# A change to a kernel

A Trainium2 kernel in raw Bass. Each change is traced through the code before it is run; then its result is given, and at the end why.

## The inputs

From the reference program:

~~~python
D_MODEL = 1024
BATCH = 1
SEQ = 512
DEPTH = 2
N_MIXERS = 2
N_Q_HEADS = 16
N_KV_HEADS = 2
HEAD_DIM = 64
QKV_DIM = (N_Q_HEADS + 2 * N_KV_HEADS) * HEAD_DIM
WINDOW = 128
ATTN_BLOCK = 128
N_REL_BUCKETS = 32
REL_MAX_DISTANCE = 128
CONV_DIM = D_MODEL
CONV_WIDTH = 3
N_GROUPS = 4
EXPERTS_PER_GROUP = 8
N_EXPERTS = N_GROUPS * EXPERTS_PER_GROUP
TOP_K_IN_GROUP = 2
EXPERT_FF = 512
MOE_BLOCK = 128
RMS_EPS = 1e-5
N_ATTN_LAYERS = (DEPTH + 1) // 2
N_CONV_LAYERS = DEPTH // 2
kernel_name = "hybrid_swa_shortconv_hmoe"
_drawn_inputs = setup_inputs
def setup_inputs(seed: int = 0) -> dict:
    key = jax.random.key(seed)
    ks = jax.random.split(key, 24)
    f32 = jnp.float32
    nrm = lambda k, shape, s: (jax.random.normal(k, shape, f32) * s)
    D = D_MODEL
    return {
        "x": nrm(ks[0], (BATCH, SEQ, D), 1.0),
        "norm_mix": 1.0 + nrm(ks[1], (DEPTH, D), 0.02),
        "norm_ffn": 1.0 + nrm(ks[2], (DEPTH, D), 0.02),
        "final_norm": 1.0 + nrm(ks[3], (D,), 0.02),
        "rel_bias": nrm(ks[4], (N_REL_BUCKETS, N_Q_HEADS), 0.5),
        "attn_w_qkv": nrm(ks[5], (N_ATTN_LAYERS, D, QKV_DIM), D ** -0.5),
        "attn_b_qkv": nrm(ks[6], (N_ATTN_LAYERS, QKV_DIM), 0.02),
        "attn_w_o": nrm(ks[7], (N_ATTN_LAYERS, N_Q_HEADS * HEAD_DIM, D), (N_Q_HEADS * HEAD_DIM) ** -0.5),
        "attn_b_o": nrm(ks[8], (N_ATTN_LAYERS, D), 0.02),
        "attn_sinks": nrm(ks[9], (N_ATTN_LAYERS, N_Q_HEADS), 1.0),
        "conv_w_in": nrm(ks[10], (N_CONV_LAYERS, D, 3 * CONV_DIM), D ** -0.5),
        "conv_w": nrm(ks[11], (N_CONV_LAYERS, CONV_WIDTH, CONV_DIM), CONV_WIDTH ** -0.5),
        "conv_w_out": nrm(ks[12], (N_CONV_LAYERS, CONV_DIM, D), CONV_DIM ** -0.5),
        "moe_w_group": nrm(ks[13], (DEPTH, D, N_GROUPS), D ** -0.5),
        "moe_b_group": nrm(ks[14], (DEPTH, N_GROUPS), 0.01),
        "moe_w_expert": nrm(ks[15], (DEPTH, D, N_EXPERTS), D ** -0.5),
        "moe_b_expert": nrm(ks[16], (DEPTH, N_EXPERTS), 0.01),
        "moe_w_gate_up": nrm(ks[17], (DEPTH, N_EXPERTS, D, 2 * EXPERT_FF), D ** -0.5),
        "moe_w_down": nrm(ks[18], (DEPTH, N_EXPERTS, EXPERT_FF, D), EXPERT_FF ** -0.5),
    }
def setup_inputs(seed=0):
    import zlib
    import numpy as np
    out = dict(_drawn_inputs(seed))
    spreads = {}
    factors = {}
    for name, (base, spread) in spreads.items():
        noise = np.random.default_rng([zlib.crc32(name.encode()), seed]).standard_normal(out[name].shape)
        drawn = base * np.exp(spread * noise) if base else spread * noise
        out[name] = __import__('jax').numpy.asarray(drawn.astype(out[name].dtype))
    for name, factor in factors.items():
        out[name] = (out[name] * factor).astype(out[name].dtype)
    return out
~~~

## The kernel

This version passes the check below. Parts that the changes do not touch are left out, as marked.

~~~python
from contextlib import ExitStack
import concourse.bass as bass
from concourse import mybir
P = 128
F32R = mybir.dt.float32r
F32 = mybir.dt.float32
I32 = mybir.dt.int32
U32 = mybir.dt.uint32
ALU = mybir.AluOpType
ACT = mybir.ActivationFunctionType
X = mybir.AxisListType.X
BLOCK = 64
BIG_SLOTS = 2
SMALL_SLOTS = 2
RMS_EPS = 1e-5
MASKED = -1e30
# ... lines 17 to 23 stand in the diff
    import numpy as np
    exact = BUCKETS // 2
    d = np.arange(WINDOW)
# ... lines 27 to 30 left out
def build_trunk(nc, x, norm_mix, norm_ffn, final_norm, rel_bias, w_qkv, b_qkv, w_o, b_o, sinks,
                w_in, conv_w, w_out, w_group, b_group, w_expert, b_expert, w_gate_up, w_down, out):
    _, T, D = x.shape
    TT, DT = T // P, D // P
    L, E = w_gate_up.shape[0], w_gate_up.shape[1]
    FF = w_down.shape[2]
    FT = FF // P
    NG = w_group.shape[2]
    EG = E // NG
    H = sinks.shape[1]
    HD = 64
    KV = (w_qkv.shape[2] - H * HD) // (2 * HD)
    HG = H // KV
    GP = 8
    NR = GP + E
    ROUNDS = T // BLOCK
    HALF = D // 2
    PAIRS = E // 2
    LAST_CUTS = 4
    NONE = 2 * T
    with ExitStack() as ctx:
        def sb(name, shape, dt=F32):
            return ctx.enter_context(nc.sbuf_tensor(name, shape, dt))
        def sem(name):
            return ctx.enter_context(nc.semaphore(name))
        ctx.enter_context(nc.allow_non_contiguous_dma(reason="small parameters, once"))
        shared = {"big": [P, BIG_SLOTS, DT, D],
                  "small": [P, SMALL_SLOTS, FT, D],
                  "xr": [P, TT, D],
                  "xt": [P, DT, T],
                  "arena": [P, ARENA]}
        with ExitStack() as first:
            plain = {k: first.enter_context(nc.sbuf_tensor(k, shape, F32)) for k, shape in shared.items()}
        rounded = {k: sb(k + "_parts", shape, F32R) for k, shape in shared.items()}
        big, small, xr, xt, arena = (plain[k] for k in shared)
        h = sb("h", [P, TT, D])
        gain = sb("gain", [P, D])
        ident = sb("ident", [P, P])
        upper = sb("upper", [P, P])
        ones = sb("ones", [P, P])
        iota = sb("iota", [P, BLOCK])
        base = sb("base", [P, TT])
        wr = sb("wr", [P, DT, NR])
        br = sb("br", [P, NR])
        eps = sb("eps", [P, 1])
        warm = sb("warm", [P, 1])
        ss = sb("ss", [P, TT])
        rstd = sb("rstd", [P, TT])
        rank = sb("rank", [P, TT, E])
# ... lines 80 to 92 stand in the diff
                    n *= s
                a = arena[:, self.at:self.at + n]
                self.at += n
                assert self.at <= ARENA, self.at
# ... lines 97 to 101 left out
        cut = Carve()
        bias = cut(KV, HG, 2 * P)
        scores = cut(2, HG, 2 * P)
        probsT = cut(HG, 2, P)
        bo = cut(D)
        keys = cut(KV, T)
        values = cut(TT, KV * HD)
        bq = cut(DT + 2)
        bk = bq[:, DT:DT + 1]
        bv = bq[:, DT + 1:DT + 2]
        sink = cut(KV, HG)
        peak = cut(3, HG)
        sums = cut(3, HG)
        sink_e = cut(3, HG)
        rden = cut(3, HG)
        valuesT = probsT.rearrange("p a b c -> p (a b c)")[:, 0:T]
        early_small = scores.rearrange("p a b c -> p (a b c)")
        toe = early_small[:, 0:3 * P]
# ... lines 120 to 126 stand in the diff
        def parts(a):
            return bass.AP(tensor=rounded[a.tensor.name], offset=a.offset, ap=[list(x) for x in a.ap])
# ... lines 129 to 152 stand in the diff
        x_in = [sem(f"x_in{t}") for t in range(TT)]
        rows_done = sem("rows_done")
        consts_ready = sem("consts_ready")
# ... lines 156 to 160 left out
        dve_step = sem("dve_step")
# ... lines 162 to 179 left out
        squares = sem("squares")
# ... lines 181 to 185 left out
        xt_ps = sem("xt_ps")
# ... lines 187 to 209 left out
        oT_ready = sem("oT_ready")
        mix_ps = sem("mix_ps")
        mix_used = sem("mix_used")
# ... lines 213 to 232 stand in the diff
                self.hid_ready = sem(f"hid_ready_{tag}")
                self.turned = sem(f"turned_{tag}")
                self.hidT_ready = sem(f"hidT_ready_{tag}")
                self.down_done = sem(f"down_done_{tag}")
                self.row_ready = [sem(f"row_ready{j}_{tag}") for j in range(2)]
                self.scattered = [sem(f"scattered{j}_{tag}") for j in range(2)]
        main = [Stage(f"m{l}") for l in range(L)]
        over = [Stage(f"o{l}") for l in range(L)]
# ... lines 241 to 243 left out
        QC = D // QUARTERS
        BIG_EXPERT = [2, 2 + E + QUARTERS + 1]
        BIG_CONV = 2 + E
# ... lines 247 to 251 left out
        def down_slot(odd, j):
            return (late.rearrange("p a b c -> p (a b) c"), xt[:].rearrange("p (a b) c -> p a (b c)", a=FT))[j] \
# ... lines 254 to 270 left out
        CONV_W = DT * 3 * P
# ... lines 272 to 276 left out
        def out_weights(k):
            at = 2 * CONV_W + k * D if k < 2 else (k - 2) * D
# ... lines 279 to 284 left out
        def _(sp):
            def load_big(n, src, dst):
                sp.dma_start(dst, src).then_inc(big_in[big_slot(n)], 16)
            def load_experts_over(l):
                sp.wait_ge(route_ready, l + 1)
                most = sp.value_load(fullest[0:1, 0:1], min_val=0, max_val=T)
                with sp.If(most > BLOCK):
                    with sp.Fori(1, ROUNDS) as r:
                        with sp.If(most > r * BLOCK):
                            with sp.Fori(0, PAIRS) as i:
                                sp.wait_ge(over[l].selected, r * PAIRS + i + (1 - PAIRS))
# ... lines 296 to 301 left out
                            sp.wait_ge(over[l].down_done, r * E)
# ... lines 303 to 354 left out
            sp.dma_start(sink_row, sinks[0:1, :].to_broadcast([P, H])).then_inc(attn_in, 16)
            load_big(0, w_qkv[0, :, 0:H * HD].rearrange("(k p) n -> p k n", p=P), big[:, 0])
            sp.dma_start(bo, b_o[0:1, :].to_broadcast([P, D])).then_inc(bo_in, 16)
# ... lines 358 to 368 left out
            sp.dma_start(br[:, 0:NG], b_group[0:1, :].to_broadcast([P, NG])).then_inc(router_in[0], 16)
            sp.dma_start(br[:, GP:NR], b_expert[0:1, :].to_broadcast([P, E])).then_inc(router_in[0], 16)
            load_experts(0, [(pT_ps, 4 * TT * KV), (mix_ps, 2 * TT)], [(mix_ps, 2 * TT), (mix_ps, 2 * TT)])
            load_experts_over(0)
            for q in range(QUARTERS):
# ... lines 374 to 378 left out
                if q < BIG_SLOTS:
                    sp.wait_ge(main[0].gu_done, E - BIG_SLOTS + q + 1)
# ... lines 381 to 392 left out
            for t in range(TT):
                sp.wait_ge(xr_ready, 4 * TT + t + 1)
                sp.dma_start(out[0, t * P:(t + 1) * P, :], xr[:, t, :]).then_inc(out_done, 16)
            sp.wait_ge(out_done, 16 * TT)
        @block.gpsimd
        def _(pool):
            nc.gpsimd.memset(eps[:], RMS_EPS).then_inc(eps_ready, 1)
            nc.gpsimd.memset(ident[:], 0.0).then_inc(pool_step, 1)
# ... lines 401 to 414 left out
            for v in range(2):
                cols = slice(v * KV * HD, (v + 1) * KV * HD)
                nc.gpsimd.tensor_copy(parts(high[:, :, cols]), w[:, :, cols]).then_inc(kv_high, 1)
                pool.wait_ge(kv_high, v + 1)
                nc.gpsimd.tensor_tensor(parts(w[:, :, cols]), w[:, :, cols], parts(high[:, :, cols]), ALU.subtract)\
# ... lines 420 to 426 left out
            for k in range(DT):
                w, high = mix_weights(k)
                nc.gpsimd.tensor_copy(parts(high), w).then_inc(wo_high, 1)
                pool.wait_ge(wo_high, k + 1)
                nc.gpsimd.tensor_tensor(parts(w), w, parts(high), ALU.subtract).then_inc(wo_split, 1)
            def scatter(S, l, j, i):
                pool.wait_ge(S.row_ready[j], i + 1)
                pool.sem_inc(pool_mark, 1)
                nc.gpsimd.indirect_dma_start(
                    out=rows_dram[l], out_offset=bass.IndirectOffsetOnAxis(ap=where[:, j:j + 1], axis=0),
                    in_=y_rows[:, j, :], in_offset=None,
# ... lines 438 to 443 stand in the diff
                pool.wait_ge(route_ready, l + 1)
                most = pool.value_load(fullest[0:1, 0:1], min_val=0, max_val=T)
                with pool.If(most > BLOCK):
                    with pool.Fori(1, ROUNDS) as r:
                        with pool.If(most > r * BLOCK):
                            with pool.Fori(0, PAIRS) as i:
                                for j in range(2):
                                    scatter(over[l], l, j, r * PAIRS + i - PAIRS)
                                for j in range(2):
                                    pool.wait_ge(over[l].scattered[j], (r * PAIRS + i + (1 - PAIRS)) * 16)
# ... lines 454 to 463 left out
        def _(act):
            def load_gain(i):
                src = [norm_mix[0:1, :], norm_ffn[0:1, :], norm_mix[1:2, :], norm_ffn[1:2, :],
                       final_norm.rearrange("(a d) -> a d", a=1)][i]
                act.dma_start(gain[:], src.to_broadcast([P, D])).then_inc(gain_in, 16)
            def load_router(l):
                act.dma_start(wr[:, :, 0:NG], w_group[l].rearrange("(p k) n -> p k n", p=P)).then_inc(router_in[l], 16)
                act.dma_start(wr[:, :, GP:NR], w_expert[l].rearrange("(p k) n -> p k n", p=P)).then_inc(router_in[l], 16)
                act.dma_start(br[:, 0:NG], b_group[l:l + 1, :].to_broadcast([P, NG])).then_inc(router_in[l], 16)
                act.dma_start(br[:, GP:NR], b_expert[l:l + 1, :].to_broadcast([P, E])).then_inc(router_in[l], 16)
            def root(i, t):
                if i == 0:
                    act.wait_ge(x_in[t], 16)
                elif i % 2 == 1:
# ... lines 478 to 484 stand in the diff
                nc.scalar.activation(rstd[:, t:t + 1], ss[:, t:t + 1], ACT.Sqrt,
                                     bias=eps[:], scale=1.0 / D).then_inc(root_ready, 1)
            def take_turned(i, t):
                if i in (0, 2):
                    if i == 2 and t == 0:
                        act.wait_ge(h_ready, 2)
                    for half in range(2):
                        act.wait_ge(xt_ps, 8 * i + 2 * t + half + 1)
                        nc.scalar.activation(parts(xt[:, 4 * half:4 * half + 4, t * P:(t + 1) * P]),
                                             ps[(2 * t + half) % 4][:].rearrange("p (a b) -> p a b", b=P), ACT.Copy)\
                            .then_inc(xt_high, 1)
                    return
# ... lines 497 to 502 stand in the diff
                    if t >= 1 and i < 4:
                        take_turned(i, t - 1)
# ... lines 505 to 510 stand in the diff
            act.wait_ge(eps_ready, 1)
            nc.scalar.activation(warm[:], eps[:], ACT.Sqrt)
            def split_high(w, high):
                nc.scalar.activation(parts(high), w, ACT.Copy).then_inc(w_high, 1)
# ... lines 515 to 521 left out
            nc.scalar.activation(keys[HD:P, 0, :], keys[0:HD, 0, :], ACT.Copy)
            nc.scalar.activation(keys[0:HD, 1, :], keys[HD:P, 1, :], ACT.Copy).then_inc(keys_ready, 1)
            def att_exp(u):
# ... lines 525 to 528 left out
                for k in range(HG):
                    nc.scalar.activation(unit_scores[b][:, k, 0:hi], unit_scores[b][:, k, 0:hi], ACT.Exp,
                                         bias=peak[:, b, k:k + 1], accum_out=sums[:, b, k:k + 1])\
                        .then_inc(probs_ready, 1)
            def att_scale(u):
# ... lines 534 to 536 left out
                for k in range(HG // 2, HG):
                    nc.scalar.activation(unit_scores[b][:, k, 0:hi], unit_scores[b][:, k, 0:hi], ACT.Copy,
                                         scale=rden[:, b, k:k + 1]).then_inc(scaled_act, 1)
            def att_turn(u):
                for f in range(4):
                    act.wait_ge(pT_ps, 4 * u + f + 1)
                    nc.scalar.activation(probsT[:, 2 * f:2 * f + 2],
                                         turned_bank(u, f)[:].rearrange("p (a c q) -> p a c q", a=2, c=2),
                                         ACT.Copy).then_inc(pT_ready, 1)
            def att_take_out(u):
                n, g = u // KV, u % KV
                act.wait_ge(o_ps, u + 1)
                nc.scalar.activation(parts(xt[:, 4 * g:4 * g + 4, n * P:(n + 1) * P]),
                                     ps[6][:].rearrange("p (a b) -> p a b", b=P), ACT.Copy).then_inc(oT_high, 1)
# ... lines 551 to 559 left out
            att_take_out(U - 1)
            def router(l):
                act.wait_ge(shift_ready, 2 * l + 1)
# ... lines 563 to 574 stand in the diff
            def take_hidden(S, n, j):
                act.wait_ge(S.turned, n + 1)
                nc.scalar.activation(hidT[:, j], ps[4 + j][:, 0:FT * BLOCK].rearrange("p (a b) -> p a b", a=FT),
                                     ACT.Copy).then_inc(S.hidT_ready, 1)
# ... lines 579 to 590 stand in the diff
                pair(S, PAIRS - 1, last=True)
                act.wait_ge(route_ready, l + 1)
                most = act.value_load(fullest[0:1, 0:1], min_val=0, max_val=T)
                with act.If(most > BLOCK):
                    with act.Fori(1, ROUNDS) as r:
# ... lines 596 to 601 stand in the diff
                            act.nop()
                        act.nop()
                    act.nop()
                with act.Else():
                    act.nop()
# ... lines 607 to 612 stand in the diff
                    act.wait_ge(conv_in[q % 2], 16 * 3 * (q // 2 + 1))
                if j >= 2:
                    act.wait_ge(gates_ps, j - 1)
# ... lines 616 to 628 left out
            for j in range(DT):
# ... lines 630 to 632 left out
                nc.scalar.activation(c_gate[:, j % 2, :], ps[3 * (j % 2) + 1][:], ACT.Copy).then_inc(c_ready, 1)
# ... lines 634 to 637 left out
                    split_out(range(5))
                if j == DT - 1:
                    split_out(range(5, DT))
# ... lines 641 to 646 stand in the diff
            def turn_tile(i, t):
                pe.wait_ge(xr_ready, TT * i + t + 1)
                for half in range(2):
# ... lines 650 to 652 left out
                    for a in range(4):
                        d = half * 4 + a
                        mm = nc.tensor.transpose(ps[f % 4][:, a * P:(a + 1) * P],
                                                 xr[:, t, d * P:(d + 1) * P], ident[:])
                    mm.then_inc(xt_ps, 1)
# ... lines 658 to 663 left out
            def split_product(bank, left, left_low, right, right_low, start, stop):
                for a, b in ((left, right), (left, right_low), (left_low, right)):
                    mm = nc.tensor.matmul(bank, parts(a), parts(b), start=start and a is left and b is right,
                                          stop=stop and a is left_low)
                return mm
# ... lines 669 to 671 left out
            nc.tensor.transpose(ps[6][0:H, 0:BUCKETS], rel[0:BUCKETS, :], ident[0:BUCKETS, 0:BUCKETS])
# ... lines 673 to 676 left out
            for v in range(2):
                pe.wait_ge(kv_split, v + 1)
                cols = slice(v * KV * HD, (v + 1) * KV * HD)
                for k in range(DT):
                    mm = split_product(ps[4 + v][:], high[:, k, cols], w[:, k, cols], xt[:, k, :], xt_low[:, k],
                                       k == 0, k == DT - 1)
                mm.then_inc(qk_ps, 1)
            for j in range(DT):
# ... lines 685 to 687 left out
                for k in range(DT):
                    mm = split_product(ps[4 + j % 2][:], high[:, k, :], w[:, k, :], xt[:, k, :], xt_low[:, k],
                                       k == 0, k == DT - 1)
                mm.then_inc(qk_ps, 1)
                if j == 1:
                    for t in range(TT):
                        mm = nc.tensor.transpose(ps[7][:, t * P:(t + 1) * P], valuesT[:, t * P:(t + 1) * P], ident[:])
                    mm.then_inc(values_ps, 1)
            U = TT * KV
            def att_scores(u):
                n, g = u // KV, u % KV
                hi = 1 if n == 0 else 2
                for hh in range(HG):
# ... lines 701 to 706 left out
                    mm = nc.tensor.matmul(ps[bank][:, col:col + hi * P],
# ... lines 708 to 710 left out
                    if hh % 4 == 3:
                        mm.then_inc(score_ps, 1)
            def att_turn(u):
                n = u // KV
                for f in range(4):
# ... lines 716 to 721 left out
                    for a in range(2):
                        for c in range(2):
                            if n == 0 and c == 1:
                                continue
                            mm = nc.tensor.transpose(turned_bank(u, f)[:, (2 * a + c) * P:(2 * a + c + 1) * P],
                                                     unit_scores[u % 3][:, 2 * f + a, c * P:(c + 1) * P], ident[:])
                    mm.then_inc(pT_ps, 1)
            def att_out(u):
# ... lines 730 to 733 left out
                last = 0 if n == 0 else 1
                for c in range(last + 1):
                    for half in range(2):
                        mm = nc.tensor.matmul(ps[6][half * HD:(half + 1) * HD, :],
# ... lines 738 to 740 left out
                mm.then_inc(o_ps, 1)
# ... lines 742 to 751 left out
            def logits(l, t):
# ... lines 753 to 756 left out
                for d in range(DT):
                    mm = nc.tensor.matmul(ps[4][:, t * NR:(t + 1) * NR], xt[:, d, t * P:(t + 1) * P], wr[:, d, :],
                                          start=(d == 0), stop=(d == DT - 1))
                mm.then_inc(logits_ps, 1)
            def project(first, i, product):
                for t in range(TT):
                    for ks in ([range(5), range(5, DT)] if t == 0 else [range(DT)]):
                        for half in range(2):
# ... lines 765 to 767 left out
                            for k in ks:
                                mm = product(ps[6 + f % 2][:], t, half, k)
                            if k == DT - 1:
                                mm.then_inc(mix_ps, 1)
# ... lines 772 to 778 left out
            def attention_product(bank, t, half, k):
# ... lines 780 to 782 left out
                cols = slice(half * HALF, (half + 1) * HALF)
# ... lines 784 to 787 left out
            def router(l):
                pe.wait_ge(mask_ready, l + 1)
                ranks = ps[5][:, 0:TT * E].rearrange("p (t e) -> p t e", e=E)
                nc.tensor.matmul(ranks[:, 0:TT], upper[:], rt[:, :, 224:256], start=True, stop=False)
                for t in range(TT - 1):
                    mm = nc.tensor.matmul(ranks[:, t + 1:TT], ones[:],
                                          rt[:, t:t + 1, 224:256].to_broadcast([P, TT - 1 - t, E]),
                                          start=False, stop=(t == TT - 2))
# ... lines 796 to 811 stand in the diff
                    if cuts and k % (DT // LAST_CUTS) == 0:
                        pe.wait_ge(cuts[k * LAST_CUTS // DT], 16)
                    for half in range(2):
                        mm = nc.tensor.matmul(ps[2 + j][half * BLOCK:(half + 1) * BLOCK, :],
                                              xg[:, k, j * BLOCK:(j + 1) * BLOCK], w[:, k, half * FF:(half + 1) * FF],
                                              start=(k == 0), stop=(k == DT - 1))
                mm.then_inc(S.gu_done, 1)
            def turn_hidden(S, n, j):
                pe.wait_ge(S.hid_ready, n + 1)
                pe.sem_inc(pe_mark, 1)
                for k in range(FT):
                    mm = nc.tensor.transpose(ps[4 + j][:, k * BLOCK:(k + 1) * BLOCK],
                                             hid[BLOCK:P, j, k * P:(k + 1) * P], ident[BLOCK:P, BLOCK:P])
                mm.then_inc(S.turned, 1)
            def down(S, n, j, w):
                pe.wait_ge(S.hidT_ready, n + 1)
                for k in range(FT):
                    for half in range(2):
                        mm = nc.tensor.matmul(ps[6 + j][half * BLOCK:(half + 1) * BLOCK, :], hidT[:, j, k, :],
                                              w[:, k, half * HALF:(half + 1) * HALF],
                                              start=(k == 0), stop=(k == FT - 1))
                mm.then_inc(S.down_done, 1)
# ... lines 834 to 844 stand in the diff
                def finish(m, odd, j):
                    down_loaded(pe, l, m, odd, j)
                    down(S, (m * 2 + odd) * 2 + j, j, down_slot(odd, j))
                def pair(m, odd):
                    i = m * 2 + odd
                    up(i, 0)
# ... lines 851 to 859 stand in the diff
                    pair(m, 1)
                    pair(m + 1, 0)
# ... lines 862 to 867 left out
                pe.wait_ge(route_ready, l + 1)
                most = pe.value_load(fullest[0:1, 0:1], min_val=0, max_val=T)
                with pe.If(most > BLOCK):
                    with pe.Fori(1, ROUNDS) as r:
# ... lines 872 to 879 stand in the diff
                                    gate_up(over[l], j, big[:, j])
                                for j in range(2):
                                    turn_hidden(over[l], q * 2 + j, j)
                                    down(over[l], q * 2 + j, j, small[:, j])
# ... lines 884 to 892 left out
            for j in range(DT):
# ... lines 894 to 897 left out
                for g in range(3):
                    for k in range(DT):
                        mm = split_product(ps[3 * (j % 2) + g][:], high[:, 3 * k + g, :], w[:, 3 * k + g, :],
                                           xt[:, k, :], xt_low[:, k], k == 0, k == DT - 1)
                mm.then_inc(gates_ps, 1)
# ... lines 903 to 915 left out
        def _(dve):
            steps = [0]
            V = nc.vector
            def step(ins):
                ins.then_inc(dve_step, 1)
                steps[0] += 1
                dve.wait_ge(dve_step, steps[0])
# ... lines 923 to 933 left out
            def take_turned(i, t):
# ... lines 935 to 942 left out
                dve.wait_ge(xt_ps, 8 * i + 2 * t + 2)
# ... lines 944 to 961 left out
            for b, lo, hi in bucket_bounds():
                x0, x1 = P - 1 + lo, P + hi
                ins = V.tensor_copy(toe[0:H, x0:x1], ps[6][0:H, b:b + 1].to_broadcast([H, x1 - x0]))
            ins.then_inc(toe_ready, 1)
# ... lines 966 to 968 left out
            def split_low(n, w, high):
                dve.wait_ge(w_high, n + 1)
                V.tensor_tensor(parts(w), w, parts(high), ALU.subtract).then_inc(w_split, 1)
# ... lines 972 to 974 left out
            for g in range(KV):
                half = slice(g * HD, (g + 1) * HD)
                ins = V.tensor_scalar(backwards(keys[half, g, :]), ps[4][half, :], bk[half, :], None, ALU.add)
            ins.then_inc(qk_ready, 1)
# ... lines 979 to 991 left out
            def att_bias(u):
# ... lines 993 to 996 left out
                for hh in range(HG):
# ... lines 998 to 1000 left out
                    ins = V.tensor_tensor_reduce(unit_scores[b][:, k, 0:hi], ps[k // 2][:, (k % 2) * 2 * P:(k % 2) * 2 * P + hi],
                                                 bias[:, g, k, 0:hi], 1.0, PAD, ALU.add, ALU.max, peak[:, b, k:k + 1])
                    ins.then_inc(score_ready, 1)
# ... lines 1004 to 1021 left out
            def att_take_out(u):
                n, g = u // KV, u % KV
                dve.wait_ge(oT_high, u + 1)
                V.tensor_tensor(parts(xt_low[:, 4 * g:4 * g + 4, n]), ps[6][:].rearrange("p (a b) -> p a b", b=P),
                                parts(xt[:, 4 * g:4 * g + 4, n * P:(n + 1) * P]), ALU.subtract).then_inc(oT_ready, 1)
# ... lines 1027 to 1054 left out
            def router(l):
# ... lines 1056 to 1072 left out
                for t in range(TT):
                    ins = V.max(gm[:, t, :], gp[:, t, :])
# ... lines 1075 to 1077 left out
                V.tensor_tensor(eg, lg[:, :, 0:NG], gm[:, :, 0:1].to_broadcast([P, TT, NG]),
                                ALU.subtract).then_inc(shift_ready, 1)
                dve.wait_ge(shift_ready, 2 * l + 1)
                step(V.tensor_copy(gi, idx[:, :, 0:1]))
                step(V.tensor_tensor(og, iota[:, 0:NG].unsqueeze(1).to_broadcast([P, TT, NG]),
                                     gi.to_broadcast([P, TT, NG]), ALU.is_equal))
                step(V.tensor_tensor(prod.rearrange("p t (g j) -> p t g j", g=NG),
                                     lg[:, :, GP:NR].rearrange("p t (g j) -> p t g j", g=NG),
                                     og.unsqueeze(3).to_broadcast([P, TT, NG, EG]), ALU.mult))
                step(V.tensor_reduce(ig, prod.rearrange("p t (g j) -> p t j g", g=NG), X, ALU.add))
                for t in range(TT):
                    ins = V.max(em[:, t, :], ig[:, t, :])
                step(ins)
                for t in range(TT):
                    V.max_index(idx[:, t, :], em[:, t, :], ig[:, t, :])
                V.tensor_tensor(p2, em[:, :, 1:2], em[:, :, 0:1], ALU.subtract).then_inc(shift_ready, 1)
                dve.wait_ge(shift_ready, 2 * l + 2)
                step(V.tensor_copy(rt[:, :, 29:31], idx[:, :, 0:2]))
                step(V.scalar_tensor_tensor(out=rt[:, :, 29:31], in0=gi.to_broadcast([P, TT, 2]), scalar=float(EG),
                                            in1=rt[:, :, 29:31], op0=ALU.mult, op1=ALU.add))
                V.tensor_tensor(m2, io, i2.to_broadcast([P, TT, E]), ALU.is_equal)
                step(V.tensor_tensor(m12, io, i1.to_broadcast([P, TT, E]), ALU.is_equal))
                V.tensor_tensor(m12, m12, m2, ALU.add).then_inc(mask_ready, 1)
                dve.wait_ge(mask_ready, l + 1)
                V.scalar_tensor_tensor(out=dest[:], in0=m2, scalar=-float(T),
                                       in1=base[:].unsqueeze(2).to_broadcast([P, TT, E]), op0=ALU.mult, op1=ALU.add)
                dve.wait_ge(exp_ready, 2 * l + 2)
                step(V.tensor_reduce(gs, eg, X, ALU.add))
# ... lines 1106 to 1124 stand in the diff
                dve.wait_ge(S.silu_ready, n + 1)
                V.tensor_tensor(hid[BLOCK:P, j, :].rearrange("q (k p) -> q p k", p=P),
                                silu[BLOCK:P, j, :].rearrange("q (p k) -> q p k", p=P),
# ... lines 1128 to 1134 stand in the diff
                    for c in range(2):
                        ins = V.tensor_scalar(where_f[c * BLOCK:(c + 1) * BLOCK, j:j + 1],
                                              ps[4][j * BLOCK:(j + 1) * BLOCK, j:j + 1], -2.0, float(2 * NONE + c),
                                              ALU.mult, ALU.add)
                ins.then_inc(S.where_ready, 1)
            def take_rows(S, n, i, j, free=None):
                dve.wait_ge(S.down_done, n + 1)
                if j == 0:
                    dve.wait_ge(S.where_ready, i + 1)
                    if free is not None:
# ... lines 1145 to 1148 left out
            def experts(l):
                S = main[l]
                find_rows(S, 0)
                def pair(i, free, last=False):
                    if not last:
# ... lines 1154 to 1157 left out
                    if not last:
# ... lines 1159 to 1164 left out
                dve.wait_ge(route_ready, l + 1)
                most = dve.value_load(fullest[0:1, 0:1], min_val=0, max_val=T)
                with dve.If(most > BLOCK):
                    for j in range(2):
                        dve.wait_ge(S.scattered[j], 16 * PAIRS)
                    with dve.Fori(1, ROUNDS) as r:
                        with dve.If(most > r * BLOCK):
                            V.tensor_scalar(rank[:], rank[:], -float(BLOCK), None, ALU.add).then_inc(round_ready[l], 1)
                            dve.wait_ge(round_ready[l], r)
                            dve.sem_inc(dve_mark, 1)
                            with dve.Fori(0, PAIRS) as i:
# ... lines 1176 to 1182 left out
                                for j in range(2):
                                    dve.wait_ge(over[l].scattered[j], (q + 1) * 16)
# ... lines 1185 to 1196 left out
            for b in range(2):
                ins = V.memset(z[:, b, 0:2], 0.0)
            step(ins)
            dve.wait_ge(router_in[1], 16 * 7)
            for j in range(DT):
# ... lines 1202 to 1211 left out
                V.tensor_tensor(parts(gated_low[:, j, :]), conv, parts(gated[:, j, :]), ALU.subtract).then_inc(conv_ready, 1)
# ... lines 1213 to 1240 left out
~~~

## The check

Each version is built for the chip and then run in the instruction-level simulator with its race detector on. The run must end, and the outputs must be finite and agree with the reference within bounds. A version can fail by a data race, a semaphore race, a deadlock, NaN or inf, wrong values, a read of memory that it has not written, or a refusal by the build. The simulator fills memory that was never written with NaN and refuses most reads of bytes that still belong to an earlier tile.

## Change 1, to the kernel above

~~~diff
--- before.py
+++ after.py
@@ -17,7 +17,7 @@
 PAD = -3e38
 WINDOW = 128
 BUCKETS = 32
-ARENA = 13056
+ARENA = 13328
 MAX_DIST = 128
 def bucket_bounds():
     import math
@@ -80,13 +80,14 @@
         dest = sb("dest", [P, TT, E])
         gate1 = sb("gate1", [P, TT])
         gate2 = sb("gate2", [P, TT])
+        most_f = sb("most_f", [P, 1])
         fullest = sb("fullest", [P, 1], I32)
         ps = [ctx.enter_context(nc.psum_tensor(f"ps{i}", [P, 512], F32)) for i in range(8)]
         toeplitz = nc.dram_tensor("toeplitz", [H, 3 * P], F32, kind="Internal").ap()
         rows_dram = [nc.dram_tensor(f"rows{l}", [2 * NONE, HALF], F32, kind="Internal").ap() for l in range(L)]
         class Carve:
-            def __init__(self):
-                self.at = 0
+            def __init__(self, at=0):
+                self.at = at
             def __call__(self, *shape):
                 n = 1
                 for s in shape:
@@ -120,7 +121,7 @@
         rel = early_small[:, 3 * P:3 * P + H]
         b_rows = early_small[:, 4 * P:5 * P]
         sink_row = early_small[:, 5 * P:5 * P + H]
-        squared = keys.rearrange("p a b -> p (a b)")
+        squares_at = keys.rearrange("p a b -> p (a b)")
         def backwards(a):
             *lead, (step, n) = [list(x) for x in a.ap]
             return bass.AP(tensor=a.tensor, offset=a.offset + (n - 1) * step, ap=[*lead, [-step, n]])
@@ -129,24 +130,28 @@
         xt_low = xr[:].rearrange("p t (d c) -> p d t c", c=P)
         spare = small[:].rearrange("p s a b -> p (s a b)")
         cut = Carve()
+        gated = cut(DT, T)
+        gated_low = cut(DT, T)
+        behind = cut.at
         c_gate = cut(2, T)
         z = cut(2, T + 2)
         conv = cut(T)
-        gated = cut(DT, T)
-        gated_low = cut(DT, T)
         cw = cut(3, DT)
         cut = Carve()
+        late = cut(2, 2, D)
         rt = cut(TT, 256)
-        sel = cut(TT, 2, BLOCK)
-        dcol = cut(TT, 2)
         xg = cut(DT, 2 * BLOCK)
         silu = cut(2, FF)
-        hid = cut(2, FF)
         hidT = cut(2, FT, BLOCK)
+        sel = cut(TT, 2, BLOCK)
+        assert cut.at == behind
+        x_high = cut(TT, D)
         y_rows = cut(2, HALF)
+        dcol = cut(TT, 2)
         where_f = cut(2)
         where = cut(2).bitcast(I32)
-        late = cut(2, 2, D)
+        picked = rt.rearrange("p t c -> p (t c)")
+        hid = gain[:].rearrange("p (j f) -> p j f", j=2)
         early = xt[:].rearrange("p (a k b) c -> p a k (b c)", a=2, k=2)
         stage = [early[:, 0], early[:, 1], late[:, 0], late[:, 1]]
         assert L == 2 and T == 512 and D == 1024 and HG == 8 and KV == 2
@@ -213,20 +218,21 @@
         gates_ps = sem("gates_ps")
         c_ready = sem("c_ready")
         conv_ready = sem("conv_ready")
-        total_ps = sem("total_ps")
         logits_ps = sem("logits_ps")
         shift_ready = sem("shift_ready")
         exp_ready = sem("exp_ready")
         mask_ready = sem("mask_ready")
         rank_ps = sem("rank_ps")
         route_ready = sem("route_ready")
+        x_high_ready = sem("x_high_ready")
+        x_split = sem("x_split")
         rows_in = [sem(f"rows_in{t}") for t in range(TT)]
         out_done = sem("out_done")
         class Stage:
             def __init__(self, tag):
                 self.selected = sem(f"selected_{tag}")
                 self.gathered = sem(f"gathered_{tag}")
-                self.xg_ready = sem(f"xg_ready_{tag}")
+                self.rows_taken = sem(f"rows_taken_{tag}")
                 self.where_ready = sem(f"where_ready_{tag}")
                 self.gu_done = sem(f"gu_done_{tag}")
                 self.silu_ready = sem(f"silu_ready_{tag}")
@@ -438,6 +444,11 @@
                     bounds_check=2 * NONE - 1, oob_is_err=False).then_inc(S.scattered[j], 16)
             for l in range(L):
                 S = main[l]
+                for t in range(TT):
+                    pool.wait_ge(x_high_ready, TT * l + t + 1)
+                    pool.wait_ge(xt_ps, 8 * (2 * l + 1) + 2 * t + 2)
+                    nc.gpsimd.tensor_tensor(parts(xr[:, t, :]), xr[:, t, :], parts(x_high[:, t]), ALU.subtract)\
+                        .then_inc(x_split, 1)
                 with pool.Fori(0, PAIRS) as i:
                     for j in range(2):
                         scatter(S, l, j, i)
@@ -478,7 +489,8 @@
                     act.wait_ge(mix_used, TT * (i - 1) + 2 * t + 2)
                 else:
                     act.wait_ge(h_ready, TT * (i // 2 - 1) + t + 1)
-                nc.scalar.activation(squared, h[:, t, :], ACT.Square, accum_out=ss[:, t:t + 1]).then_inc(squares, 1)
+                nc.scalar.activation(x_high[:, t] if i % 2 else squares_at, h[:, t, :], ACT.Square,
+                                     accum_out=ss[:, t:t + 1]).then_inc(squares, 1)
                 act.wait_ge(squares, TT * i + t + 1)
                 if i > 0:
                     act.wait_ge(xr_ready, TT * (i - 1) + t + 1)
@@ -497,6 +509,7 @@
                 act.wait_ge(xt_ps, 8 * i + 2 * t + 1)
                 nc.scalar.activation(xt[:, 0:4, t * P:(t + 1) * P],
                                      ps[2 * t % 4][:].rearrange("p (a b) -> p a b", b=P), ACT.Copy).then_inc(xt_even, 1)
+                nc.scalar.activation(parts(x_high[:, t]), xr[:, t, :], ACT.Copy).then_inc(x_high_ready, 1)
             def norm(i):
                 for t in range(TT):
                     root(i, t)
@@ -505,6 +518,7 @@
                 if i < 4:
                     take_turned(i, TT - 1)
                     act.wait_ge(xr_ready, TT * (i + 1))
+                if i in (0, 2):
                     load_gain(i + 1)
             load_gain(0)
             act.dma_start(rel[0:BUCKETS, :], rel_bias).then_inc(rel_in, 16)
@@ -563,12 +577,17 @@
                 nc.scalar.activation(rt[:, :, 16:20], rt[:, :, 16:20], ACT.Exp).then_inc(exp_ready, 1)
                 act.wait_ge(shift_ready, 2 * l + 2)
                 nc.scalar.activation(rt[:, :, 20:21], rt[:, :, 20:21], ACT.Exp).then_inc(exp_ready, 1)
+            def take_picked(S, i):
+                act.wait_ge(S.gathered, i * 2 + 1)
+                for half in range(2):
+                    ins = nc.scalar.activation(picked[:, half * HALF:(half + 1) * HALF], ps[half][:], ACT.Copy)
+                ins.then_inc(S.rows_taken, 1)
             def take(S, i):
-                act.wait_ge(S.gathered, i + 1)
+                act.wait_ge(S.gathered, i * 2 + 2)
                 for half in range(2):
                     ins = nc.scalar.activation(xg[:, 4 * half:4 * half + 4, :],
                                                ps[half][:].rearrange("p (a b) -> p a b", a=4), ACT.Copy)
-                ins.then_inc(S.xg_ready, 1)
+                ins.then_inc(S.rows_taken, 1)
             def swish(S, n, j):
                 act.wait_ge(S.gu_done, n + 1)
                 nc.scalar.activation(silu[BLOCK:P, j, :], ps[2 + j][0:BLOCK, :], ACT.Silu).then_inc(S.silu_ready, 1)
@@ -579,12 +598,15 @@
             def pair(S, i, last=False):
                 for j in range(2):
                     swish(S, i * 2 + j, j)
-                for j in range(2):
-                    take_hidden(S, i * 2 + j, j)
+                take_hidden(S, i * 2, 0)
+                if not last:
+                    take_picked(S, i + 1)
+                take_hidden(S, i * 2 + 1, 1)
                 if not last:
                     take(S, i + 1)
             def experts(l):
                 S = main[l]
+                take_picked(S, 0)
                 take(S, 0)
                 with act.Fori(0, PAIRS - 1) as i:
                     pair(S, i)
@@ -596,6 +618,7 @@
                         with act.If(most > r * BLOCK):
                             with act.Fori(0, PAIRS) as i:
                                 q = r * PAIRS + i - PAIRS
+                                take_picked(over[l], q)
                                 take(over[l], q)
                                 pair(over[l], q, last=True)
                         with act.Else():
@@ -607,6 +630,7 @@
             norm(1)
             router(0)
             experts(0)
+            load_gain(2)
             def split_conv(j):
                 if j * P % QC == 0:
                     q = j * P // QC
@@ -641,6 +665,7 @@
             norm(3)
             router(1)
             experts(1)
+            load_gain(4)
             norm(4)
         @block.tensor
         def _(pe):
@@ -796,16 +821,24 @@
                 mm.then_inc(rank_ps, 1)
                 for t in range(TT):
                     mm = nc.tensor.matmul(ps[7][:, 0:E], ones[:], rt[:, t, 224:256], start=(t == 0), stop=(t == TT - 1))
-                mm.then_inc(total_ps, 1)
-            def gather(S, i):
+                mm.then_inc(rank_ps, 1)
+            def pick(S, i):
                 pe.wait_ge(S.selected, i + 1)
+                for t in range(TT):
+                    for x in (x_high, xr):
+                        for half in range(2):
+                            mm = nc.tensor.matmul(ps[half][:], parts(sel[:, t].rearrange("p j s -> p (j s)")),
+                                                  parts(x[:, t, half * HALF:(half + 1) * HALF]),
+                                                  start=(t == 0 and x is x_high), stop=(t == TT - 1 and x is xr))
+                mm.then_inc(S.gathered, 1)
+            def turn_picked(S, i):
+                for t in range(TT):
+                    nc.tensor.matmul(ps[4][:, 0:2], sel[:, t, :, :], dcol[:, t, :],
+                                     start=(t == 0), stop=(t == TT - 1))
+                pe.wait_ge(S.rows_taken, i * 2 + 1)
                 for d in range(DT):
-                    for t in range(TT):
-                        mm = nc.tensor.matmul(ps[d // 4][:, (d % 4) * P:(d % 4 + 1) * P], xr[:, t, d * P:(d + 1) * P],
-                                              sel[:, t, :, :], start=(t == 0), stop=(t == TT - 1))
-                for t in range(TT):
-                    mm = nc.tensor.matmul(ps[4][:, 0:2], sel[:, t, :, :], dcol[:, t, :],
-                                          start=(t == 0), stop=(t == TT - 1))
+                    mm = nc.tensor.transpose(ps[d // 4][:, (d % 4) * P:(d % 4 + 1) * P],
+                                             picked[:, d * P:(d + 1) * P], ident[:])
                 mm.then_inc(S.gathered, 1)
             def gate_up(S, j, w, cuts=None):
                 for k in range(DT):
@@ -834,11 +867,13 @@
             def experts(l):
                 S = main[l]
                 b0 = BIG_EXPERT[l]
-                gather(S, 0)
+                pe.wait_ge(x_split, TT * (l + 1))
+                pick(S, 0)
+                turn_picked(S, 0)
                 def up(i, j):
                     big_loaded(pe, b0 + j, i)
                     if j == 0:
-                        pe.wait_ge(S.xg_ready, i + 1)
+                        pe.wait_ge(S.rows_taken, i * 2 + 2)
                     gate_up(S, j, big[:, big_slot(b0 + j)])
                 def turn(m, odd, j):
                     turn_hidden(S, (m * 2 + odd) * 2 + j, j)
@@ -851,9 +886,10 @@
                     up(i, 1)
                     pe.wait_ge(S.where_ready, i + 1)
                     turn(m, odd, 0)
+                    pick(S, i + 1)
                     finish(m, odd, 0)
                     turn(m, odd, 1)
-                    gather(S, i + 1)
+                    turn_picked(S, i + 1)
                     finish(m, odd, 1)
                 pair(0, 0)
                 with pe.Fori(0, PAIRS // 2 - 1) as m:
@@ -872,8 +908,9 @@
                         with pe.If(most > r * BLOCK):
                             with pe.Fori(0, PAIRS) as i:
                                 q = r * PAIRS + i - PAIRS
-                                gather(over[l], q)
-                                pe.wait_ge(over[l].xg_ready, q + 1)
+                                pick(over[l], q)
+                                turn_picked(over[l], q)
+                                pe.wait_ge(over[l].rows_taken, q * 2 + 2)
                                 pe.wait_ge(over[l].where_ready, q + 1)
                                 pe.wait_ge(over_in[l], (r * PAIRS + i + (1 - PAIRS)) * 64)
                                 for j in range(2):
@@ -1106,19 +1143,19 @@
                 step(V.scalar_tensor_tensor(out=s2, in0=p2, scalar=1.0, in1=gs, op0=ALU.add, op1=ALU.mult))
                 step(V.reciprocal(gate1[:].unsqueeze(2), s2))
                 V.tensor_tensor(gate2[:].unsqueeze(2), gate1[:].unsqueeze(2), p2, ALU.mult)
-                dve.wait_ge(rank_ps, l + 1)
+                dve.wait_ge(rank_ps, 2 * l + 1)
                 step(V.scalar_tensor_tensor(out=rank[:], in0=ps[5][:, 0:TT * E].rearrange("p (t e) -> p t e", t=TT),
                                             scalar=1.0, in1=m12, op0=ALU.add, op1=ALU.mult))
                 step(V.tensor_scalar(rank[:], rank[:], -1.0, None, ALU.add))
                 select(main[l], slice(0, 2))
-                dve.wait_ge(total_ps, l + 1)
-                V.tensor_reduce(rt[:, 0, 130:131], ps[7][:, 0:E], X, ALU.max).then_inc(dve_step, 1)
+                dve.wait_ge(rank_ps, 2 * l + 2)
+                V.tensor_reduce(most_f[:], ps[7][:, 0:E], X, ALU.max).then_inc(dve_step, 1)
                 steps[0] += 1
                 dve.wait_ge(dve_step, steps[0])
-                V.tensor_copy(fullest[:], rt[:, 0, 130:131]).then_inc(route_ready, 1)
+                V.tensor_copy(fullest[:], most_f[:]).then_inc(route_ready, 1)
             def select(S, pair_at):
                 ranks = rank[:, :, pair_at]
-                V.tensor_tensor(sel, iota[:].unsqueeze(1).unsqueeze(1).to_broadcast([P, TT, 2, BLOCK]),
+                V.tensor_tensor(parts(sel), iota[:].unsqueeze(1).unsqueeze(1).to_broadcast([P, TT, 2, BLOCK]),
                                 ranks.unsqueeze(3).to_broadcast([P, TT, 2, BLOCK]), ALU.is_equal)
                 V.tensor_copy(dcol, dest[:, :, pair_at]).then_inc(S.selected, 1)
             def hidden(S, n, j):
@@ -1128,7 +1165,7 @@
                                 ps[2 + j][BLOCK:P, :].rearrange("q (p k) -> q p k", p=P), ALU.mult)\
                     .then_inc(S.hid_ready, 1)
             def find_rows(S, i, taken=None):
-                dve.wait_ge(S.gathered, i + 1)
+                dve.wait_ge(S.gathered, i * 2 + 2)
                 if taken is not None:
                     dve.wait_ge(S.row_ready[0], taken)
                 for j in range(2):
~~~

### Trace

1. Hunks in order.
 - ARENA goes 13056 to 13328.
 - `most_f` [P,1] is added, and `Carve` takes a start.
 - `squared` becomes `squares_at`.
 - The conv carve is reordered; the expert carve puts `late` first, adds `x_high`, makes `picked` an alias of `rt` and `hid` an alias of `gain`.
 - Semaphores: `total_ps` leaves, `x_high_ready` and `x_split` arrive, `xg_ready` becomes `rows_taken`.
 - Pool subtracts `x_high` from `xr`.
 - Act: squares of odd norms go to `x_high`, a rounded copy is added, `load_gain(2)` and `load_gain(4)` move behind the experts, and `take_picked` is new.
 - PE: `gather` becomes `pick` (banks 0, 1) and `turn_picked` (banks 4, 0, 1).
 - DVE: `rank_ps` counts two per layer, `sel` is written rounded, and `find_rows` waits `gathered` at `i * 2 + 2`.

2. Carves, in words.
 - Attention: bias 0-4096, scores to 8192, probsT to 10240, bo to 11264, keys to 12288, values to 12800, the rest to 12922.
 - Conv: gated to 4096, gated_low to 8192 (`behind`), c_gate to 9216, z to 10244, conv to 10756, cw to 10780.
 - Experts: late 4096, rt 5120, xg 6144, silu 7168, hidT 7680, sel 8192, so `assert cut.at == behind` holds. Then x_high to 12288, y_rows to 13312, dcol 13320, where_f 13322, where 13324, which is below 13328.

3. SBUF bytes per partition: big 65536, small 32768, xr 16384, xt 16384, arena 53312, making 184384. h and gain bring 204864, three squares 206400, iota 206656. wr 1280, br 160, rank and dest 1024, and small columns of about 100 bytes give about 209.2 KB. The Trainium skill's SBUF page leaves about 208 KiB, 212992 bytes. Rounding a dozen small tensors up to 32 bytes does not use the remaining 3.7 KB. Space closes.

4. Does `picked` destroy live routing data? `take_picked(S, 0)` needs `gathered` 1, so `pick` 0 has finished and so has the PE router, which read `rt[:, :, 224:256]`; the PSUM and TensorE pages put matmul completion in program order. DVE reads p2, m12, gs and dest's m2 before `select`, whose copy gives `selected`. The one later rt use, column 130, is now `most_f`. Closed by `V.tensor_reduce(most_f[:], ...)`.

5. Does `hid` in `gain` collide with a norm? DVE reads gain for norm 1 before the router, then writes hid. Act issues `load_gain(2)` after its last `take_hidden`, which waited `turned` for both j, in the overflow branch too; PE has then read every hid. Loads remain in order 0,1,2,3,4, so `gain_in` counts agree. norm(2) is after the load, so no cycle forms.

6. x split. For l=0,t=0 Act copies `xr` into `parts(x_high)` and raises `x_high_ready` to 1. Pool waits 1 and `xt_ps` 8+2=10, so PE has turned both halves before xr changes in place. For l=1,t=3 the waits are 8 and 24+8=32. PE waits `x_split` 4, then 8. The next xr writer is DVE in norm 2, after the experts' rows. Pool operands are SBUF only, with the same form as the existing weight split. `sel`, `x_high` and `xr` are all written through `parts` before the rounded matmul reads them.

7. Trips by hand. Pair 0: `pick(0)` gives gathered 1, Act copies, rows_taken 1, `turn_picked(0)` gives gathered 2, `take` gives rows_taken 2, and `up(0,0)` waits 2.
 Inside pair 0: `turn(0)`, `pick(1)` gives 3, `finish(0)`, `turn(1)`, `turn_picked(1)` waits rows_taken 3 and gives 4, `finish(1)`. Act: swish, swish, `take_hidden` 0, `take_picked(1)` on 3, `take_hidden` 1, `take(1)` on 4. No wait points backward.
 Pair 7: gathered 17 and 18 for pair 8. Pair 14 makes 31 and 32; the last pair picks nothing, and Act passes `last=True`. Overflow q=0 uses fresh semaphores: 1, 2, then rows_taken 2.

8. Could `pick(i+1)`, now before `finish(0)`, wait for a `select` that needs `finish(0)`? The DVE pair body begins with `if not last:` and its lines are left out. The printed text shows no select behind `take_rows`; no cycle is shown.

9. PSUM. `pick(i+1)` overwrites banks 0, 1 after `up(i,0)` waited `i * 2 + 2`, so the previous take is over. Bank 4's dest matmul comes after `finish(0)`, whose `hidT_ready` wait proves Act has read the hidden transpose; the next `turn` waits `where_ready`. Bank 7 totals are read by DVE before any hid exists, hence before `down` j=1. The first pick follows `x_split` and `selected`, so the norm's transposes have been taken from banks 0-3.

10. Reuse of buffers. `picked` is rewritten only after gathered `2i+2`; `xg` after gathered for i+1, which lies behind `up(i,1)` on PE. `sel` and `dcol` are held until `find_rows` sees `i * 2 + 2`, issued after the dest matmul and the transposes. The wait was doubled, so it covers dcol's new later read.

11. Values. Pick yields [slot, D] from one-hot columns times high plus low; start is at t=0 of `x_high` and stop at t=3 of `xr`, per half bank. Transposes put feature block d into `ps[d // 4]`, the layout that gather wrote. Finite and equal within rounding.

12. `late` now covers bias in layer 0 and gated in layer 1. The printed waits `pT_ps` 32 and `mix_ps` 8 both follow the last bias read. In layer 1 the old late, 6156-10252, already met the old gated and gated_low, so its omitted wait had to follow the conv product; the new place meets only gated.

13. Squares in odd norms now reach bo: `x_high[:, 2]` is exactly 10240-11264. Act writes it after `mix_used` 6, while tile 3 may be pending. If the omitted DVE evacuation still added `bo` per tile, that would be a race. The readers of bo are left out. The old late reached 10252, twelve words into bo, which suggests bo is consumed earlier but proves nothing without its gate. Tiles 0 and 1 hit probsT, which PE finished reading before any mix; tile 3 hits keys, as before. Open for tile 2.

14. cw stays at 10756 but is now under x_high. Its loads are left out; `dve.wait_ge(router_in[1], 16 * 7)` suggests three loads beside `load_router(1)`. The printed Act sequence has no `load_router` up to `experts(0)`; issued behind it, every pick is finished. A load elsewhere stays unseen. In layer 1, conv has used c_gate, z and cw before `mix_used` 10 allows the first square, and gated and gated_low lie below 8192, so tiles not yet projected survive.

15. `rank_ps` reads 1 and 2 in layer 0, 3 and 4 in layer 1, all from PE in order; the printed waits agree.

16. Weighing: every printed count, bank and alias closes. The riskiest access is the square into `x_high[:, 2]` over bo, with cw second; no printed line orders a conflicting reader against it, but none shows such a reader either. The riskiest printed one is the in-place `xr` subtract, closed by `pool.wait_ge(xt_ps, 8 * (2 * l + 1) + 2 * t + 2)`. The forecast is a pass, with a race over bo or cw as the remaining doubt.

Verdict before the run: it passes the check (chance of passing: 71 in 100).

### Result

The version read memory that it had not written, or went out of bounds.

~~~text
RuntimeError: Attempt to read data for sbuf tensor arena (id: 10) accessed memory that's potentially conflicting with
  - arena_parts (line 53, 
~~~

## Trying a fix

The message refuses a read through `arena` (id 10) of bytes held by `arena_parts`, the float32r tensor over the same memory; "line 53, " belongs to that second tensor, and there the message is cut, so the reading instruction is not named. Change 1 makes `select` write `parts(sel)`, thus through `arena_parts`. `pick` reads it through `parts`, but `turn_picked` still passes plain `sel[:, t, :, :]` beside `dcol`, after `selected`. Step 6 checked only the rounded readers. A repair can read those bytes through `arena_parts` and keep the fp32 product: hence a float32 view of `parts(sel[:, t])`. Undoing the rounded write would break `pick`. The printed readers of `x_high` and split `xr` already use `parts`; `picked` is written and read plain.

~~~diff
--- before.py
+++ after.py
@@ -834,5 +834,5 @@
             def turn_picked(S, i):
                 for t in range(TT):
-                    nc.tensor.matmul(ps[4][:, 0:2], sel[:, t, :, :], dcol[:, t, :],
+                    nc.tensor.matmul(ps[4][:, 0:2], parts(sel[:, t]).bitcast(F32), dcol[:, t, :],
                                      start=(t == 0), stop=(t == TT - 1))
                 pe.wait_ge(S.rows_taken, i * 2 + 1)
~~~

Both readers of `sel` now go through the tensor that wrote it, and the row product stays float32 on both sides with the same shape, so counts, space and values do not move. The view relies on `bitcast` keeping `arena_parts` as owner, as `where` keeps `arena`. The remaining doubt is a second fault behind this one: `cw` or `bo` under `x_high`, whose loads and readers are left out. A pass is somewhat likelier than not. Chance of passing: 66 in 100.

The patched version passed the check.

The run confirms the one-line patch as a whole; it was not run on a chip. The patch adds no wait and gives up no part of the change. It only quiets the check: the product in `turn_picked` stays float32 and reads the same bytes at the same addresses as before, and only the tensor named as their owner differs. The pass shows no error over `bo` or `cw`. The forecast's "whose loads and readers are left out" is false for `bo`: its load is printed, `sp.dma_start(bo, b_o[0:1, :]...)`.

## Why change 1 failed

The deciding rule comes from the stated check and its message: most reads of bytes must be made under the tensor that last wrote them, even where a second tensor shares their addresses. `parts` keeps the offset and swaps only the tensor. Before the change, `select` wrote `sel` plain and both matmuls in `gather` read it plain, so writer and readers agreed. `S.selected` orders the write before the read in either version.

On a chip. Only the checker objects to this; by the code and the pages no harm to the result on a chip follows (not run).

The trace in hindsight. Step 6 was true in what it states but incomplete. It said "`sel`, `x_high` and `xr` are all written through `parts` before the rounded matmul reads them" and stopped at that reader. Steps 9 and 10 visited the destination matmul in `turn_picked` only for bank 4 and for how long `sel` and `dcol` are held, not for the tensor it reads through.

Step 16's "every printed count, bank and alias closes" was therefore false. The doubts of steps 13 and 14, over `bo` and `cw`, concern lines that the patched version keeps unchanged, and that version passed with the race detector on.

To carry over. When a change moves the write of a buffer to a second tensor that shares its bytes, list every reader of that buffer and check that each reads through the same tensor. Checking only the reader for which the change was made misses the others.
